# A change to a kernel

A Trainium2 kernel in raw Bass. Each change is traced through the code before it is run; then its result is given, and at the end why.

## The inputs

From the reference program:

~~~python
D_MODEL = 1024
BATCH = 1
SEQ = 512
DEPTH = 1
DEC_BATCH = 8
DEC_SEQ = 1
PAST_LEN = 4096
PAGE_SIZE = 128
N_META = 16
RWKV_WIDTH = D_MODEL // 2
RWKV_HEAD_DIM = 64
RWKV_HEADS = RWKV_WIDTH // RWKV_HEAD_DIM
DECAY_LORA = 64
AAA_LORA = 64
GATE_LORA = 128
SHIFT_WIDTH = 3 * RWKV_WIDTH + DECAY_LORA + AAA_LORA + GATE_LORA
LNX_EPS = 64e-5
RET_WIDTH = D_MODEL // 2
RET_HEADS = 4
RET_KEY_DIM = RET_WIDTH // RET_HEADS
RET_VAL_DIM = RET_WIDTH // RET_HEADS
RET_CHUNK = 128
ROPE_BASE = 10000.0
IN_WIDTH = SHIFT_WIDTH + 4 * RET_WIDTH + 2 * D_MODEL
N_GROUPS = 4
EXPERTS_PER_GROUP = 4
N_EXPERTS = N_GROUPS * EXPERTS_PER_GROUP
TOP_K = 2
EXPERT_FF = 256
RMS_EPS = 1e-6
kernel_name = "rwkv7_retention_hier_moe_step"
F32 = jnp.float32
_drawn_inputs = setup_inputs
def setup_inputs(seed: int = 0) -> dict:
    key = jax.random.key(seed)
    ks = jax.random.split(key, 40)
    n = lambda i, shape, s: jax.random.normal(ks[i], shape, F32) * s
    L = DEPTH
    return {
        'x_prompt': n(0, (BATCH, SEQ, D_MODEL), 1.0),
        'x_sample': n(1, (DEC_BATCH, DEC_SEQ, D_MODEL), 1.0),
        'state_wkv': n(2, (L, DEC_BATCH, RWKV_HEADS, RWKV_HEAD_DIM, RWKV_HEAD_DIM), 1.0),
        'state_shift': n(3, (L, DEC_BATCH, SHIFT_WIDTH), 1.0),
        'state_ret': n(4, (L, DEC_BATCH, RET_HEADS, RET_KEY_DIM, RET_VAL_DIM), 0.5),
        'meta_tokens': n(5, (N_META, D_MODEL), 1.0),
        'norm1_g': 1.0 + n(6, (L, D_MODEL), 0.05),
        'w_in': n(7, (L, D_MODEL, IN_WIDTH), D_MODEL ** -0.5),
        'shift_mu': jax.random.uniform(ks[8], (L, SHIFT_WIDTH), F32),
        'decay_w0': jax.random.uniform(ks[9], (L, RWKV_WIDTH), F32, -6.0, 1.0),
        'decay_up': n(10, (L, DECAY_LORA, RWKV_WIDTH), 0.1),
        'aaa_a0': n(11, (L, RWKV_WIDTH), 0.1),
        'aaa_up': n(12, (L, AAA_LORA, RWKV_WIDTH), 0.5 * AAA_LORA ** -0.5),
        'gate_up': n(13, (L, GATE_LORA, RWKV_WIDTH), GATE_LORA ** -0.5),
        'k_k': 0.85 + n(14, (L, RWKV_WIDTH), 0.05),
        'k_a': 1.0 + n(15, (L, RWKV_WIDTH), 0.05),
        'r_k': n(16, (L, RWKV_HEADS, RWKV_HEAD_DIM), 0.1),
        'lnx_w': 1.0 + n(17, (L, RWKV_WIDTH), 0.05),
        'lnx_b': n(18, (L, RWKV_WIDTH), 0.01),
        'w_branch_a': n(19, (L, RWKV_WIDTH, D_MODEL), RWKV_WIDTH ** -0.5),
        'w_branch_b': n(20, (L, RET_WIDTH, D_MODEL), RET_WIDTH ** -0.5),
        'w_out': n(21, (L, D_MODEL, D_MODEL), D_MODEL ** -0.5),
        'norm2_g': 1.0 + n(22, (L, D_MODEL), 0.05),
        'router_group_w': n(23, (L, D_MODEL, N_GROUPS), D_MODEL ** -0.5),
        'router_group_b': n(24, (L, N_GROUPS), 0.01),
        'router_expert_w': n(25, (L, D_MODEL, N_EXPERTS), D_MODEL ** -0.5),
        'router_expert_b': n(26, (L, N_EXPERTS), 0.01),
        'expert_w_gate': n(27, (L, N_EXPERTS, D_MODEL, EXPERT_FF), D_MODEL ** -0.5),
        'expert_w_up': n(28, (L, N_EXPERTS, D_MODEL, EXPERT_FF), D_MODEL ** -0.5),
        'expert_w_down': n(29, (L, N_EXPERTS, EXPERT_FF, D_MODEL), EXPERT_FF ** -0.5),
        'final_norm_g': 1.0 + n(30, (D_MODEL,), 0.05),
    }
def setup_inputs(seed=0):
    import zlib
    import numpy as np
    out = dict(_drawn_inputs(seed))
    spreads = {}
    factors = {'lnx_b': 5.41, 'router_group_b': 7.312, 'router_expert_b': 8.0}
    for name, (base, spread) in spreads.items():
        noise = np.random.default_rng([zlib.crc32(name.encode()), seed]).standard_normal(out[name].shape)
        drawn = base * np.exp(spread * noise) if base else spread * noise
        out[name] = jnp.asarray(drawn.astype(out[name].dtype))
    for name, factor in factors.items():
        out[name] = (out[name] * factor).astype(out[name].dtype)
    return out
~~~

## The kernel

This version passes the check below. Parts that the changes do not touch are left out, as marked.

~~~python
import math
from contextlib import ExitStack
import numpy as np
import concourse.bass as bass
from concourse import mybir
F32 = mybir.dt.float32
I32 = mybir.dt.int32
BF16 = mybir.dt.bfloat16
ALU = mybir.AluOpType
ACT = mybir.ActivationFunctionType
AX = mybir.AxisListType
P = 128
D = 1024
KD = D // P
META, SEQ, NB = 16, 512, 8
TP = META + SEQ
T = TP + NB
# ... lines 18 to 29 left out
TT = (T + P - 1) // P
LASTT = T - (TT - 1) * P
CAP = 96
ROUNDS = (T + CAP - 1) // CAP
# ... lines 34 to 39 stand in the diff
    return NG * (e % EPG) + e // EPG
def expert_at(i):
    return EPG * (i % NG) + i // NG
VEC = {}
# ... lines 44 to 51 left out
for _name, _w in [("ident", P), ("bones", P), ("ones", P), ("tri", P), ("reset", TP), ("lev", len(LEVELS) * C),
                  ("lev0t", C), ("eye", C), ("ai", 2 * C), ("tie", 16),
                  ("valid", TT), ("slot", SLOTS), ("more", ROUNDS - 1), ("split", 4 * TT),
# ... lines 55 to 61 left out
def constants():
    t = np.zeros((P, NCON), np.float32)
    def put(name, a):
        o, w = CON[name]
        a = np.asarray(a, np.float32).reshape(a.shape[0], -1)
        t[:a.shape[0], o:o + w] = a
    p = np.arange(P)
    put("ident", np.eye(P))
# ... lines 70 to 99 left out
    put("slot", np.broadcast_to(np.arange(SLOTS), (P, SLOTS)))
    put("more", np.broadcast_to(np.arange(1, ROUNDS) * CAP, (P, ROUNDS - 1)))
    put("split", np.tile(np.stack(np.broadcast_arrays(p[:, None], np.arange(TT)[None] - UNUSED // P), 2), (1, 2, 1)))
# ... lines 103 to 105 left out
GAMMA = [float(1.0 - 2.0 ** (-5.0 - h)) for h in range(RH)]
# ... lines 107 to 229 left out
def hybrid_step(nc, I, O):
    with ExitStack() as ctx:
        E = ctx.enter_context
        sem_names = set()
        def sem(name):
            assert name not in sem_names
            sem_names.add(name)
            return E(nc.semaphore(name))
        NARENA = 51840
        arena = E(nc.sbuf_tensor("arena", [P, NARENA], F32))
        top = [0]
        def at(n, *dims, start=None):
            if start is None:
                start = top[0]
                top[0] += n
            assert start + n <= NARENA, (start, n)
            a = arena[:, start:start + n]
            if len(dims) == 2:
                return a.rearrange("p (a b) -> p a b", a=dims[0])
            if len(dims) == 3:
                return a.rearrange("p (a b c) -> p a b c", a=dims[0], b=dims[1])
            if len(dims) == 4:
                return a.rearrange("p (a b c d) -> p a b c d", a=dims[0], b=dims[1], c=dims[2])
            return a
# ... lines 254 to 290 left out
        raw0 = top[0]
        raw = at(2 * (T + 1), 2, T + 1)
        top[0] = raw0
# ... lines 294 to 307 left out
        w_ba = at(KD * NP * P, KD, NP, P, start=raw0)
# ... lines 309 to 319 left out
        dummy = at(1)
        shs = at(SHIFT_TILES * NB, SHIFT_TILES, NB, start=smp0)
        shd = at(SHIFT_TILES * NB, SHIFT_TILES, NB, start=smp0 + SHIFT_TILES * NB)
        def cc(name, *dims, rows=P):
            o, w = CON[name]
            a = con[0:rows, o:o + w] if o < NKEEP else con1[0:rows, o - NKEEP:o - NKEEP + w]
            if len(dims) == 2:
                return a.rearrange("p (a b) -> p a b", a=dims[0])
            if len(dims) == 3:
                return a.rearrange("p (a b c) -> p a b c", a=dims[0], b=dims[1])
            return a
# ... lines 331 to 333 left out
        ident, bones, ones, perm = cc("ident"), cc("bones"), cc("ones"), cc("perm")
        psum = E(nc.psum_tensor("psum", [P, 4096], F32))
        def bank(b, n=512, rows=P):
            return psum[0:rows, 512 * b:512 * b + n]
# ... lines 338 to 412 left out
        def bc(a, n):
            return a.unsqueeze(len(a.shape)).broadcast_to(list(a.shape) + [n])
        def pairs(a):
            return a.unsqueeze(1).broadcast_to([a.shape[0], NP] + list(a.shape[1:]))
        a0, a1, u_gone = base + KD * KD * P, base + KD * KD * P + 6144, vec_end + 6144
        we = [at(6144, start=x) for x in (a0, a1, base, mg0, vec_end, raw0 + 4096)]
        assert a0 + 6144 * 2 <= raw0 + 4096 and raw0 + 4096 + 6144 <= mg0
        w_gu = [x[:, 0:4096].rearrange("p (k f) -> p k f", k=KD) for x in we]
# ... lines 421 to 431 stand in the diff
        junk = at(D, start=mg0 + 6144)
        assert mg0 + 6144 + D <= mg0 + 2 * KD * T
        top[0] = mg0 + 6144 + D
# ... lines 435 to 447 left out
        w_s = at(NPASS)
        c_w, place, first, d_f, off, row = [at(2 * TT, 2, TT) for _ in range(6)]
        id_f = at(NPASS)
        slot_in = at(2 * NPASS, 2, NPASS)
        assert top[0] <= mg0 + 2 * KD * T
        top[0] = u_gone
# ... lines 454 to 460 stand in the diff
        wr = at(KD * 32, KD, 32)
        logt = at(T)
        quad = at(20)
        bias = at(20)
# ... lines 465 to 472 left out
        u2b = at(2 * D, 2, D)
        assert top[0] <= base, top[0] - base
        oneb = E(nc.sbuf_tensor("oneb", [P, P], BF16))
        trib = E(nc.sbuf_tensor("trib", [P, P], BF16))
        selb = E(nc.sbuf_tensor("selb", [P, TT, NE], BF16))
        onehot = E(nc.sbuf_tensor("onehot", [P, 2, TT, P], BF16))
        to_pass = E(nc.sbuf_tensor("to_pass", [P, 2 * TT, 2, NPASS], BF16))
        w_pass = E(nc.sbuf_tensor("w_pass", [P, 2 * TT, 3, NPASS], BF16))
        c_b = E(nc.sbuf_tensor("c_b", [P, 2 * TT, 3], BF16))
        lost = E(nc.sbuf_tensor("lost", [P, TT], F32))
# ... lines 483 to 489 stand in the diff
        s_wo = [sem(f"s_wo{i}") for i in range(2)]
        s_we = [sem(f"s_we{i}") for i in range(NWE)]
        s_wd = [sem(f"s_wd{i}") for i in range(NWE)]
# ... lines 493 to 510 left out
        def rows_of(t):
            return LASTT if t == TT - 1 else P
        def u2_rows(t):
            return (yo if t // 2 == 1 else u2b)[0:rows_of(t), t % 2, :]
# ... lines 515 to 521 left out
        def route(dve, v, run, tt):
            dve.wait_ge(d_rt, 2)
            run(v.reciprocal(rstd[:, 2:TT], rstd[:, 2:TT]), d_rc)
            dve.wait_ge(d_lg, 1)
            for t in range(TT):
                n = rows_of(t)
                run(v.scalar_tensor_tensor(lg[0:n, t, :], bank(6, 512, n)[:, 20 * t:20 * t + 20], rstd[0:n, t:t + 1],
                                           bias[0:n], ALU.mult, ALU.add))
# ... lines 530 to 535 left out
            tt(eq, other, me, ALU.is_equal)
            tt(ll, ll, bc(mx, 4), ALU.subtract, s=d_ll)
            tt(eq, eq, cc("tie", 4, 4).unsqueeze(1).broadcast_to([P, NS, 4, 4]))
# ... lines 539 to 541 left out
            tt(ga, ga, bc(cc("valid"), 4))
            gax = bc(ga.rearrange("p t g -> p (t g)"), 4)
            for i in range(2):
                fv = ff[:, i].rearrange("p t (g e) -> p (t g) e", g=NG)
                run(v.scalar_tensor_tensor(fv, rank[:, TT:NS, :], float(i), gax, ALU.is_equal, ALU.mult))
            tt(selb[:, :, :], ff[:, 0], ff[:, 1], ALU.add, s=d_sel)
            tt(tq, ff, cc("code").unsqueeze(1).unsqueeze(1).broadcast_to([P, 2, TT, NE]))
# ... lines 549 to 554 left out
            tt(cnt[:, 1:ROUNDS], cnt[:, 0:1].broadcast_to([P, ROUNDS - 1]), cc("more"), ALU.is_gt)
# ... lines 556 to 560 left out
        def _(sp):
# ... lines 562 to 578 left out
            for i in range(len(WTILES)):
# ... lines 580 to 585 left out
                if i == 16 + NW:
                    sp.wait_ge(s_sn, RH)
                    sp.wait_ge(s_roq, RH)
                    sp.dma_start(O["rets"], s_new).then_inc(s_out, 16)
                    for h in range(RH):
                        job_read(sp, ("j_rst", h))
                    sp.dma_start(O["retp"], ret_st).then_inc(s_out, 16)
# ... lines 593 to 599 left out
            sp.dma_start(O["wkvp"], st[:, NCH % 2]).then_inc(s_out, 16)
            sp.wait_ge(s_raw, SHIFT_TILES)
            sp.dma_start(O["shift"], sh).then_inc(s_out, 16)
            sp.wait_ge(s_ws, NP)
            sp.dma_start(O["wkvs"], ws).then_inc(s_out, 16)
            sp.wait_ge(s_ys, NP)
            for i in range(2):
                m = slice(4 * i, 4 * i + 4)
                sp.dma_start(w_out[:, m], I["w_out"][m].rearrange("m p k c -> p m k c")).then_inc(s_wo[i], 16)
                if i == 0:
# ... lines 610 to 612 left out
                    for dst, src in ((wr[:, :, 0:20], I["w_r"]), (bias, I["b_r"])):
# ... lines 614 to 617 left out
            sp.dma_start(g_row, I["gfrow"]).then_inc(d_ld, 16)
# ... lines 619 to 624 left out
        def _(pe):
            mm = nc.tensor.matmul
# ... lines 627 to 631 left out
            def products(step, nk, rhs, part=None):
# ... lines 633 to 638 left out
                for k in range(nk) if part is None else range(part * nk // np_, (part + 1) * nk // np_):
# ... lines 640 to 643 left out
                    last = mm(ps, wt[:, i % NW, k, :], rhs[:, k, cols(hf)], start=(k == 0), stop=(k == nk - 1))
# ... lines 645 to 648 left out
            for step in STEPS:
                kind = step[0]
                if kind == "j_norm":
                    ps = open_job(step)
                    for k in range(KD):
                        pe.wait_ge(s_sq if k % 2 == 0 else s_sqa, KD // 2 * step[2] + k // 2 + 1)
                        last = mm(ps, ones, merged[:, k, cols(step[2])], start=(k == 0), stop=(k == KD - 1))
# ... lines 656 to 663 left out
                elif kind == "j_rope":
# ... lines 665 to 669 left out
                    mm(ps, perm, ret[:, j, cols(hf)], start=True, stop=True).then_inc(s_job, 1)
                elif kind in ("j_vt", "j_kt"):
# ... lines 672 to 680 left out
                    for h in range(RH):
                        src = ret[:, (8 if kind == "j_vt" else 4) + h, t * P:t * P + n]
                        last = nc.tensor.transpose(ps[:, h * P:(h + 1) * P], src, ident)
# ... lines 684 to 735 left out
                elif kind == "j_orms":
                    ps = open_job(step)
                    pe.wait_ge(s_osq, step[1] + 1)
                    mm(ps, ones, tmp[:, step[1], cols(step[2])], start=True, stop=True).then_inc(s_job, 1)
# ... lines 740 to 952 left out
        def _(act):
# ... lines 954 to 965 left out
            for step in STEPS:
# ... lines 967 to 1026 left out
                elif kind == "j_lora":
# ... lines 1028 to 1031 left out
                    else:
                        f((ly if k == "w" else b_f)[:, p, cols(hf)], job_ps(step), ACT.Sigmoid,
                          bias=vv("w0" if k == "w" else "a0", p), s=free)
# ... lines 1035 to 1049 left out
                elif kind in ("wk_a", "wk_k"):
# ... lines 1051 to 1053 left out
                    for i in (0, 1) if kind == "wk_a" else (2,):
                        act.wait_ge(s_px, 3 * c + i + 1)
                        for s in range(2):
# ... lines 1057 to 1059 left out
                            nc.scalar.activation(tok[part, i, :, :], src, ACT.Copy).then_inc(s_toks if s else s_act, 1)
# ... lines 1061 to 1119 left out
        def _(dve):
# ... lines 1121 to 1147 left out
            for step in STEPS:
# ... lines 1149 to 1250 left out
                elif kind == "kk_in":
# ... lines 1252 to 1254 left out
                    run(v.tensor_tensor_scan(ly[:, p, 0:TP], cc("reset"), ly[:, p, 0:TP], 0.0, ALU.mult, ALU.add))
                    ts(kk_f[:, p, :], k_f[:, p, :], vv("kk", p), None, ALU.mult)
                    tt(tmp[:, p, :], kk_f[:, p, :], kk_f[:, p, :], s=s_kkt)
                elif kind == "j_kkn" and step[2]:
# ... lines 1259 to 1262 left out
                    run(v.reciprocal(tmp[:, p, :], tmp[:, p, :]))
                    tt(kk_f[:, p, :], kk_f[:, p, :], tmp[:, p, :])
                elif kind == "bon_in":
# ... lines 1266 to 1268 left out
                    ts(tmp[:, p, :], b_f[:, p, :], -1.0, vv("ka", p), ALU.add, ALU.mult)
                    stt(k_f[:, p, :], tmp[:, p, :], 1.0, k_f[:, p, :], ALU.add, ALU.mult)
                    tt(b_f[:, p, :], kk_f[:, p, :], b_f[:, p, :])
                    stt(tmp[:, p, :], r_f[:, p, :], vv("rk", p), k_f[:, p, :], ALU.mult, ALU.mult, s=s_bont)
# ... lines 1273 to 1276 left out
                elif kind == "wk_prep":
# ... lines 1278 to 1289 left out
                    stt(ar[:, q, :, 0, 0:w], kk_f[:, :, x], -1.0, ep[:, q, :, 0:w], ALU.mult, ALU.mult)
# ... lines 1291 to 1297 left out
                elif kind == "wk_a":
# ... lines 1299 to 1304 left out
                    ai = pairs(cc("ai", 2, C)[:, :, 0:w])
                    tt(tp[:, 1, :, 0:w], b2[:, :, 0, 0:w], pairs(cc("lev0t")[:, 0:w]))
                    tt(tp[:, 0, :, 0:w], bank(4, 256).rearrange("t (p k) -> t p k", p=NP)[:, :, 0:w],
                       pairs(cc("lev", 6, C)[:, 0, 0:w]))
                    for i in range(2):
                        tt(tp[:, i, :, 0:w], tp[:, i, :, 0:w], pairs(cc("eye")[:, 0:w]), ALU.add, s=s_tri if i else None)
                    tt(ab[:, :, :, 0:w], b2[:, :, :, 0:w], ai, s=s_tri)
                elif kind == "wk_x":
# ... lines 1313 to 1316 left out
                    tt(xl[:, :, 0:w], bank(4, 256).rearrange("t (p k) -> t p k", p=NP)[:, :, 0:w],
                       pairs(cc("lev", 6, C)[:, l, 0:w]), s=s_xl)
                    if b == 2:
                        tt(kq[:, :, :, 0:w], bank(3).rearrange("t (p a k) -> t p a k", p=NP, a=2)[:, :, :, 0:w],
                           pairs(cc("ai", 2, C)[:, :, 0:w]), s=s_tri)
# ... lines 1322 to 1341 left out
                elif kind in ("sm_in", "j_sk", "j_sv", "sm_y", "j_sy"):
# ... lines 1343 to 1346 left out
                    eye = cc("eye").unsqueeze(1).broadcast_to([P, NB, 64])
# ... lines 1348 to 1371 left out
                elif kind == "j_mean":
# ... lines 1373 to 1375 left out
                    stt(x, job_ps(step), -1.0 / 64, x, ALU.mult, ALU.add, s=free)
                    job_read(dve, step)
                    tt(tmp[:, p, cols(hf)], x, x, s=s_vsd)
                elif kind == "j_var":
# ... lines 1380 to 1382 left out
                    run(v.reciprocal(x, x))
                    stt(y, y, vv("lnw", p), x, ALU.mult, ALU.mult)
# ... lines 1385 to 1401 left out
                elif kind == "rt_in":
                    run(v.memset(eps2[:, :], EPS))
                    run(v.tensor_scalar(lost[:, :], cc("valid"), -4096.0, 4096.0, ALU.mult, ALU.add))
# ... lines 1405 to 1407 left out
                    run(v.tensor_copy(trib[:, :], cc("tri")))
# ... lines 1409 to 1412 left out
                    tt(quad, ident[:, 0:20], ident[:, 32:52], ALU.add)
                    for i in range(2, 4):
                        tt(quad, quad, ident[:, 32 * i:32 * i + 20], ALU.add)
                    tt(wr[:, :, 0:20], wr[:, :, 0:20], bc(vec[:, o2:o2 + KD], 20), s=d_wr)
                elif kind == "x2":
                    dve.wait_ge(d_rt, 1)
                    run(v.reciprocal(rstd[:, 0:2], rstd[:, 0:2]), d_rc)
# ... lines 1420 to 1422 left out
        def _(pool):
            def x2_out(t):
                pool.wait_ge(d_xc, t + 1)
                pool.dma_start(x2_dram[t * P:t * P + rows_of(t), :], x2t[0:rows_of(t), t, :]).then_inc(d_x2w, 16)
            def u2_out(t):
                pool.wait_ge(d_u2, t + 1)
                pool.dma_start(u2_dram[t * P:t * P + rows_of(t), :], u2_rows(t)).then_inc(d_u2w[t % 2], 16)
# ... lines 1430 to 1442 left out
        q_ws = sem("q_ws")
# ... lines 1444 to 1446 left out
        q_gu = sem("q_gu")
# ... lines 1448 to 1450 left out
        q_ht = sem("q_ht")
        q_hte = sem("q_hte")
        q_dn = sem("q_dn")
        q_yo = sem("q_yo")
# ... lines 1455 to 1466 stand in the diff
        z_y = sem("z_y")
        z_out = [sem(f"z_out{i}") for i in range(2)]
        BLOCK = 32
        EVERY = 16 * NPASS // 2
        def blocks(e):
            x = [(P * e + BLOCK * c) // CAP for c in range(P // BLOCK)]
# ... lines 1473 to 1482 stand in the diff
                assert n > 0
                eng.wait_ge(s, r * per + n)
            with nc.Block() as block:
                @block.sync
                def _(sp):
                    sp.wait_ge(d_x, 3)
                    sp.wait_ge(d_lt, 2)
                    for q in range(2):
                        at_least(sp, q_g[q], EVERY, 16)
# ... lines 1492 to 1494 left out
                    for i in range(NWE, NE + 1):
                        if i < NE:
                            at_least(sp, q_gu, NPASS, last_pass(i - NWE) + 1)
                            load_gu(sp, i)
# ... lines 1499 to 1517 stand in the diff
                    sp.nop(nofuse=True)
                    with sp.If(r + 1 < rounds):
                        for i in range(4):
                            load_expert(sp, i)
                @block.gpsimd
                def _(pool):
                    def then(s, per, n):
                        at_least(pool, s, per, n)
                        pool.nop(nofuse=True)
                    def gather(e):
                        pool.indirect_dma_start(ug[:, e % 2, :], None, u2_dram,
                                                bass.IndirectOffsetOnAxis(ap=ids[:, e:e + 1], axis=0),
                                                bounds_check=T - 1, oob_is_err=False).then_inc(q_g[e % 2], 16)
                    pool.wait_ge(d_u2w[0], 16 * 3)
                    pool.wait_ge(d_u2w[1], 16 * 2)
                    then(q_id, 1, 1)
                    for e in range(2):
                        gather(e)
                    for e in range(2):
                        then(q_tr, NPASS, e + 1)
                        gather(e + 2)
                    pool.wait_ge(d_x2w, 16 * TT)
                    for e in range(NPASS):
# ... lines 1541 to 1553 stand in the diff
                    def to_channels(e):
                        at_least(pe, q_g[e % 2], EVERY, 16 * (e // 2 + 1))
                        if e:
                            at_least(pe, q_ue, NPASS, e)
                        for k in range(KD):
                            last = nc.tensor.transpose(psum[:, P * k:P * (k + 1)], ug[:, e % 2, P * k:P * (k + 1)], ident)
                        last.then_inc(q_tr, 1)
                    pe.wait_ge(d_xc, TT)
                    at_least(pe, q_tp, 1, 1)
                    for j in range(2 * TT):
                        if j % TT == 0:
                            at_least(pe, q_oh, 2, j // TT + 1)
                        last = mm(bank(5, 2 * NPASS), onehot[:, j // TT, j % TT, :], to_pass[:, j],
                                  start=(j == 0), stop=(j == 2 * TT - 1))
# ... lines 1568 to 1574 stand in the diff
                            at_least(pe, s_we[x % NWE], loads_of(x % NWE), 16 * (x // NWE + 1))
# ... lines 1576 to 1587 stand in the diff
                            at_least(pe, q_hte, NPASS, e)
                        for f in range(2):
                            last = nc.tensor.transpose(bank(4)[:, P * f:P * f + P], hh[:, P * f:P * f + P], ident)
                        last.then_inc(q_ht, 1)
                    def down(e):
                        at_least(pe, q_hte, NPASS, e + 1)
                        while seen[1] <= blocks(e)[-1][1]:
# ... lines 1595 to 1609 stand in the diff
                        for j in range(2 * TT):
# ... lines 1611 to 1671 stand in the diff
                    def gate(i):
                        at_least(act, q_gu, NPASS, i + 1)
                        if i:
                            at_least(act, q_h, NPASS, i)
# ... lines 1676 to 1714 stand in the diff
                    def tt(out, x, y, op, s):
                        v.tensor_tensor(out, x, y, op).then_inc(s, 1)
                    def rows_in(e):
                        at_least(dve, q_tr, NPASS, e + 1)
                        tt(ue[:, e % 2], psum[:, 0:1024].rearrange("p (k t) -> p k t", k=KD),
                           bc(vec[:, o2:o2 + KD], P), ALU.mult, q_ue)
# ... lines 1721 to 1725 left out
                    def mul(out, x, y):
                        run(v.tensor_tensor(out, x, y, ALU.mult))
                    o2 = VEC["norm2_g"]
                    edges = cc("edge").unsqueeze(1).unsqueeze(1).broadcast_to([P, 2, TT, NPASS + 1])
                    flat = is_pass.rearrange("p a t n -> p (a t) n")
                    run(v.tensor_tensor(d_f, place, first, ALU.add))
                    run(v.tensor_scalar(off, place, CAP - 0.5, 4096.0, ALU.is_ge, ALU.mult))
# ... lines 1733 to 1735 left out
                    run(v.scalar_tensor_tensor(row, row, -float(P), d_f, ALU.mult, ALU.add))
                    run(v.tensor_tensor(is_pass, ge[:, :, :, 0:NPASS], ge[:, :, :, 1:NPASS + 1], ALU.subtract))
                    for i in range(2):
                        tt(onehot[:, i], cc("slot").unsqueeze(1).broadcast_to([P, TT, P]), bc(row[:, i], P),
                           ALU.is_equal, q_oh)
                        if i == 0:
                            tt(to_pass[:, :, :, :], flat.unsqueeze(2).broadcast_to([P, 2 * TT, 2, NPASS]),
                               bc(cc("split", 2 * TT, 2), NPASS), ALU.mult, q_tp)
                    at_least(dve, q_pid, 1, 1)
                    run(v.tensor_copy(slot_in, bank(5, 2 * NPASS).rearrange("p (a n) -> p a n", a=2)))
                    run(v.scalar_tensor_tensor(id_f, slot_in[:, 1, :], float(P), slot_in[:, 0, :], ALU.mult, ALU.add))
                    v.tensor_scalar(ids[:, :], id_f, float(UNUSED), None, ALU.add).then_inc(q_id, 1)
                    run(v.scalar_tensor_tensor(place, off, -2.0, place, ALU.mult, ALU.add))
# ... lines 1749 to 1754 left out
                    run(v.reciprocal(sm, sm))
# ... lines 1756 to 1766 left out
                    tt(w_pass[:, :, :, :], flat.unsqueeze(2).broadcast_to([P, 2 * TT, 3, NPASS]), bc(c_b[:, :, :], NPASS),
                       ALU.mult, q_wp)
                    def hidden(e):
                        at_least(dve, q_sig, NPASS, e + 1)
                        if e:
                            at_least(dve, q_ht, NPASS, e)
                        b = bank(2 + e % 2)
# ... lines 1774 to 1779 stand in the diff
                            at_least(dve, q_wsp, 1, 1)
# ... lines 1781 to 1802 stand in the diff
    xs = np.concatenate([x["meta_tokens"], x["x_prompt"][0], x["x_sample"][:, 0]], 0)
    out["x"] = c(xs.T.reshape(KD, P, T).transpose(1, 0, 2))
    out["con"] = constants()
# ... lines 1806 to 1809 left out
    out["up_g"] = c(x["gate_up"][0])
    def tiles(w):
        return c(w.reshape(w.shape[0] // P, P, w.shape[1] // P, P).transpose(2, 1, 0, 3))
# ... lines 1813 to 1820 left out
    out["w_dn"] = c(x["expert_w_down"][0].reshape(16, 2, P, D).transpose(0, 2, 1, 3).reshape(16, P, 2048))
    out["w_r"] = c(np.concatenate([x["router_group_w"][0], x["router_expert_w"][0]], 1).reshape(KD, P, 20).transpose(1, 0, 2))
    out["b_r"] = c(np.broadcast_to(np.concatenate([x["router_group_b"][0], x["router_expert_b"][0]]), (P, 20)))
    out["gfrow"] = c(np.broadcast_to(x["final_norm_g"], (P, D)))
# ... lines 1825 to 1834 left out
OUTS = {"y": (T, D), "wkvp": (P, NP, 64), "shift": (P, SHIFT_TILES, 9), "retp": (P, RH, P),
        "wkvs": (P, NP, NB, 64), "rets": (P, RH, NB, P)}
def kernel(**inputs):
# ... lines 1838 to 1841 left out
    ins = {n: nc.dram_tensor(f"in_{n}", a.shape, F32, kind="ExternalInput").ap() for n, a in arrays.items()}
# ... lines 1843 to 1848 left out
~~~

## The check

Each version is built for the chip and then run in the instruction-level simulator with its race detector on. The run must end, and the outputs must be finite and agree with the reference within bounds. A version can fail by a data race, a semaphore race, a deadlock, NaN or inf, wrong values, a read of memory that it has not written, or a refusal by the build. The simulator fills memory that was never written with NaN and refuses most reads of bytes that still belong to an earlier tile.

## Change 1, to the kernel above

~~~diff
--- before.py
+++ after.py
@@ -34,6 +34,7 @@
 NPASS = NE * CAP // P
 NWE = 6
 UNUSED = 4096
+LATE = 3
 SHIFT_TILES = 14
 RET0, GA0, GB0 = 14, 30, 38
 def place_of(e):
@@ -421,11 +422,11 @@
         w_dn = [x[:, 4096:6144].rearrange("p (f d) -> p f d", f=2) for x in we]
         x2t = at(TT * D, TT, D, start=raw0 + 4096)
         xf = at(TT * D, TT, D, start=vec_end)
-        yf = at(TT * D, TT, D, start=raw0 + 4096)
+        late = at(LATE * D, LATE, D, start=raw0 + 4096)
         top[0] = a1 + 6144
         sig = at(FF)
         hh = at(FF)
-        hht = at(2 * P, 2, P)
+        hhts = at(4 * P, 2, 2, P)
         assert top[0] <= raw0 + 4096
         yo = at(2 * D, 2, D, start=base + 6144)
         assert base + 6144 + 2 * D <= a0
@@ -454,7 +455,6 @@
         g_row = at(D)
         ug0 = top[0]
         ug = at(2 * D, 2, D)
-        picks = at(TT * P, TT, P, start=ug0)
         ue = at(2 * D, 2, KD, P)
         assert top[0] <= base
         top[0] = ug0
@@ -483,7 +483,8 @@
         n_rounds = E(nc.sbuf_tensor("n_rounds", [P, 1], I32))
         ids = E(nc.sbuf_tensor("ids", [P, NPASS], I32))
         eps2 = E(nc.sbuf_tensor("eps2", [P, 1], F32))
-        fs = E(nc.sbuf_tensor("fs", [P, 2 * TT], F32))
+        fs = E(nc.sbuf_tensor("fs", [P, TT + LATE], F32))
+        rs = E(nc.sbuf_tensor("rs", [P, TT + LATE], F32))
         u2_dram = nc.dram_tensor("u2_rows", [T, D], F32, kind="Internal").ap()
         x2_dram = nc.dram_tensor("x2_rows", [T, D], F32, kind="Internal").ap()
         s_ba = sem("s_ba")
@@ -1455,12 +1456,11 @@
         q_yd = [sem(f"q_yd{i}") for i in range(2)]
         q_dv = sem("q_dv")
         NDV = 26
-        q_dh = sem("q_dh")
-        q_yh = sem("q_yh")
-        z_sel = sem("z_sel")
-        z_sum = sem("z_sum")
+        z_in = sem("z_in")
+        z_add = [sem(f"z_add{j}") for j in range(LATE)]
+        z_late = [sem(f"z_late{j}") for j in range(LATE)]
+        z_x = [sem(f"z_x{t}") for t in range(TT)]
         z_sq = sem("z_sq")
-        z_x = [sem(f"z_x{t}") for t in range(TT)]
         z_ss = sem("z_ss")
         z_rt = sem("z_rt")
         z_rc = sem("z_rc")
@@ -1473,10 +1473,16 @@
             if x[0] == x[1] and x[2] == x[3]:
                 return [(slice(64 * c, 64 * c + 64), x[2 * c]) for c in range(2)]
             return [(slice(BLOCK * c, BLOCK * c + BLOCK), x[c]) for c in range(P // BLOCK)]
+        FIRST_LATE = NPASS - LATE
         def last_pass(i):
             return (CAP * (i + 1) - 1) // P
         def loads_of(b):
             return 16 * len(range(b, NE, NWE))
+        assert LATE == 3
+        def hht(e):
+            return hhts[:, 1 if e == NPASS - 2 else 0]
+        def down_bank(e):
+            return 0 if e == NPASS - 2 else 6
         rounds = nc.values_load(n_rounds[0:1, 0:1], min_val=1, max_val=ROUNDS)
         with nc.Fori(0, rounds) as r:
             def at_least(eng, s, per, n):
@@ -1499,19 +1505,22 @@
                         if i > NWE:
                             at_least(sp, q_dn, NPASS, last_pass(i - 1 - NWE) + 1)
                             load_dn(sp, i - 1)
-                    at_least(sp, q_yd[0], EVERY, EVERY)
-                    sp.nop(nofuse=True)
-                    at_least(sp, q_yd[1], EVERY, EVERY - 16)
-                    sp.nop(nofuse=True)
+                    for q in range(2):
+                        at_least(sp, q_yd[q], EVERY, 16 * len(range(q, FIRST_LATE, 2)))
+                        sp.nop(nofuse=True)
                     for t in range(TT):
                         n = rows_of(t)
                         sp.dma_start(xf[0:n, t, :], x2_dram[t * P:t * P + n, :]).then_inc(z_x[t], 16)
                     for t in range(TT):
-                        at_least(sp, z_y, TT, t + 1)
+                        at_least(sp, z_y, TT + LATE, t + 1)
                         sp.nop(nofuse=True)
                         n = rows_of(t)
-                        sp.dma_start(O["y"][t * P:t * P + n, :], yf[0:n, t, :]).then_inc(z_out[t % 2], 16)
-                    at_least(sp, q_yd[1], EVERY, EVERY)
+                        sp.dma_start(O["y"][t * P:t * P + n, :], xf[0:n, t, :]).then_inc(z_out[t % 2], 16)
+                    for j in range(LATE):
+                        at_least(sp, z_late[j], 16, 16)
+                    sp.nop(nofuse=True)
+                    for q in range(2):
+                        at_least(sp, q_yd[q], EVERY, EVERY)
                     sp.nop(nofuse=True)
                     at_least(sp, z_out[0], 48, 48)
                     at_least(sp, z_out[1], 32, 32)
@@ -1541,13 +1550,30 @@
                         if e + 4 < NPASS:
                             then(q_tr, NPASS, e + 3)
                             gather(e + 4)
-                        if e == NPASS - 1:
+                        if e == FIRST_LATE:
+                            for q in range(2):
+                                then(q_yd[q], EVERY, 16 * len(range(q, FIRST_LATE, 2)))
+                            for j in range(LATE):
+                                pool.indirect_dma_start(late[:, j, :], None, x2_dram,
+                                                        bass.IndirectOffsetOnAxis(ap=ids[:, e + j:e + j + 1], axis=0),
+                                                        bounds_check=T - 1, oob_is_err=False).then_inc(z_in, 16)
+                            then(z_in, 16 * LATE, 16 * LATE)
                             for t in range(TT):
-                                at_least(pool, z_x[t], 16, 16)
+                                then(z_x[t], 16, 16)
                         then(q_yo, NPASS, e + 1)
+                        if FIRST_LATE <= e < NPASS - 1:
+                            x = late[:, e - FIRST_LATE, :]
+                            pool.tensor_tensor(x, x, yo[:, e % 2, :], ALU.add).then_inc(z_add[e - FIRST_LATE], 1)
                         pool.indirect_dma_start(x2_dram, bass.IndirectOffsetOnAxis(ap=ids[:, e:e + 1], axis=0),
                                                 yo[:, e % 2, :], None, bounds_check=T - 1, oob_is_err=False,
                                                 compute_op=ALU.add).then_inc(q_yd[e % 2], 16)
+                    then(z_out[0], 48, 48)
+                    then(z_out[1], 32, 32)
+                    for j in range(LATE):
+                        then(z_y, TT + LATE, TT + j + 1)
+                        pool.indirect_dma_start(O["y"], bass.IndirectOffsetOnAxis(
+                            ap=ids[:, FIRST_LATE + j:FIRST_LATE + j + 1], axis=0), late[:, j, :], None,
+                            bounds_check=T - 1, oob_is_err=False).then_inc(z_late[j], 16)
                 @block.tensor
                 def _(pe):
                     mm = nc.tensor.matmul
@@ -1568,7 +1594,7 @@
                     last.then_inc(q_pid, 1)
                     to_channels(0)
                     seen = [0, 0]
-                    def gate_up(i, ks):
+                    def gate_up(i):
                         at_least(pe, q_ue, NPASS, i + 1)
                         while seen[0] <= blocks(i)[-1][1]:
                             x = seen[0]
@@ -1576,12 +1602,11 @@
                             seen[0] += 1
                         if i >= 2:
                             at_least(pe, q_h, NPASS, i - 1)
-                        for k in ks:
+                        for k in range(KD):
                             for part, x in blocks(i):
                                 last = mm(bank(2 + i % 2)[part], ue[:, i % 2, k, part], w_gu[x % NWE][:, k, :],
                                           start=(k == 0), stop=(k == KD - 1))
-                        if k == KD - 1:
-                            last.then_inc(q_gu, 1)
+                        last.then_inc(q_gu, 1)
                     def hidden_in(e):
                         at_least(pe, q_h, NPASS, e + 1)
                         if e:
@@ -1595,15 +1620,13 @@
                             x = seen[1]
                             at_least(pe, s_wd[x % NWE], loads_of(x % NWE), 16 * (x // NWE + 1))
                             seen[1] += 1
-                        if e:
-                            at_least(pe, q_yo, NPASS, e)
-                        for q in range(2):
-                            for f in range(2):
+                        if e and e != NPASS - 2:
+                            at_least(pe, q_yo, NPASS, e if e < NPASS - 1 else e - 1)
+                        for f in range(2):
+                            for q in range(2):
                                 for part, x in blocks(e):
-                                    last = mm(bank(6 + q)[part], hht[:, f, part],
+                                    last = mm(bank(down_bank(e) + q)[part], hht(e)[:, f, part],
                                               w_dn[x % NWE][:, f, 512 * q:512 * q + 512], start=(f == 0), stop=(f == 1))
-                            if q == 0 and e == NPASS - 1:
-                                last.then_inc(q_dh, 1)
                         last.then_inc(q_dn, 1)
                     def weights_in():
                         at_least(pe, q_wp, 1, 1)
@@ -1611,61 +1634,20 @@
                             last = mm(bank(5)[:, 3 * NPASS:6 * NPASS], onehot[:, j // TT, j % TT, :], w_pass[:, j],
                                       start=(j == 0), stop=(j == 2 * TT - 1))
                         last.then_inc(q_wsp, 1)
-                    def rest(t, q):
-                        n = rows_of(t)
-                        if q == 0 and t < TT - 1:
-                            at_least(pe, z_x[t], 16, 16)
-                        if t == 2 and q == 0:
-                            at_least(pe, q_ws, 1, 1)
-                        mm(bank(2 * t % 8 + q, 512, n), ident[0:n, 0:n], xf[0:n, t, 512 * q:512 * q + 512],
-                           start=True, stop=False)
-                    def added(t, q):
-                        n = rows_of(t)
-                        if t == 0 and q == 0:
-                            at_least(pe, z_sel, 1, 1)
-                            at_least(pe, q_yh, 1, 1)
-                        if t == 0 and q == 1:
-                            at_least(pe, q_yo, NPASS, NPASS)
-                        if t == TT - 2 and q == 1:
-                            at_least(pe, z_x[TT - 1], 16, 16)
-                            at_least(pe, z_y, TT, 1)
-                        x = mm(bank(2 * t % 8 + q, 512, n), picks[:, t, 0:n],
-                               yo[:, (NPASS - 1) % 2, 512 * q:512 * q + 512], start=False, stop=True)
-                        if q:
-                            x.then_inc(z_sum, 1)
-                    for i in range(NPASS - 1):
-                        gate_up(i, range(KD))
+                    for i in range(NPASS):
+                        gate_up(i)
                         if i == 0:
                             weights_in()
                         else:
                             hidden_in(i - 1)
-                        to_channels(i + 1)
-                        if i:
+                        if i + 1 < NPASS:
+                            to_channels(i + 1)
+                        if 0 < i < NPASS - 2:
                             down(i - 1)
-                    gate_up(NPASS - 1, range(2))
-                    hidden_in(NPASS - 2)
-                    gate_up(NPASS - 1, range(2, 4))
+                    down(NPASS - 3)
+                    hidden_in(NPASS - 1)
                     down(NPASS - 2)
-                    gate_up(NPASS - 1, range(4, KD))
-                    rest(0, 0)
-                    rest(0, 1)
-                    rest(1, 0)
-                    hidden_in(NPASS - 1)
-                    rest(1, 1)
                     down(NPASS - 1)
-                    added(0, 0)
-                    rest(2, 0)
-                    added(0, 1)
-                    added(1, 0)
-                    added(1, 1)
-                    rest(2, 1)
-                    added(2, 0)
-                    added(2, 1)
-                    for t in range(3, TT):
-                        for q in range(2):
-                            rest(t, q)
-                        for q in range(2):
-                            added(t, q)
                 @block.scalar
                 def _(act):
                     a = nc.scalar.activation
@@ -1676,39 +1658,63 @@
                         a(sig, bank(2 + i % 2, FF), ACT.Sigmoid).then_inc(q_sig, 1)
                     def hidden_out(e):
                         at_least(act, q_ht, NPASS, e + 1)
-                        a(hht.rearrange("p f t -> p (f t)"), bank(4, 256), ACT.Copy).then_inc(q_hte, 1)
+                        if e == NPASS - 1:
+                            at_least(act, q_dn, NPASS, e - 1)
+                        a(hht(e).rearrange("p f t -> p (f t)"), bank(4, 256), ACT.Copy).then_inc(q_hte, 1)
                     def rows_out(e):
                         at_least(act, q_dn, NPASS, e + 1)
                         if e == 0:
                             at_least(act, q_ws, 1, 1)
                         if e >= 2:
                             at_least(act, q_yd[e % 2], EVERY, 16 * (e // 2))
-                        a(yo[:, e % 2, :], psum[:, 3072:4096], ACT.Copy, scale=w_s[:, e:e + 1]).then_inc(q_yo, 1)
-                    for i in range(NPASS - 1):
+                        o = 512 * down_bank(e)
+                        a(yo[:, e % 2, :], psum[:, o:o + 1024], ACT.Copy, scale=w_s[:, e:e + 1]).then_inc(q_yo, 1)
+                    squares = [0]
+                    def square(t):
+                        x = xf[0:rows_of(t), t, :] if t < TT else late[:, t - TT, :]
+                        n = x.shape[0]
+                        if t < TT:
+                            at_least(act, z_x[t], 16, 16)
+                        else:
+                            at_least(act, z_add[t - TT], 1, 1)
+                        if squares[0]:
+                            at_least(act, z_ss, TT + LATE, squares[0])
+                        a(junk[0:n], x, ACT.Square, scale=D ** -0.5, accum_out=fs[0:n, t:t + 1]).then_inc(z_ss, 1)
+                        squares[0] += 1
+                    roots = [0]
+                    def root(t):
+                        n = rows_of(t) if t < TT else P
+                        roots[0] += 1
+                        at_least(act, z_ss, TT + LATE, roots[0])
+                        a(rs[0:n, t:t + 1], fs[0:n, t:t + 1], ACT.Sqrt, bias=eps2[0:n, :]).then_inc(z_rt, 1)
+                    for i in range(NPASS - 2):
                         gate(i)
                         if i:
                             hidden_out(i - 1)
                             rows_out(i - 1)
-                    e = NPASS - 1
-                    hidden_out(e - 1)
-                    rows_out(e - 1)
-                    gate(e)
+                    gate(NPASS - 2)
+                    hidden_out(NPASS - 3)
+                    square(0)
+                    square(1)
+                    gate(NPASS - 1)
+                    hidden_out(NPASS - 2)
                     a(dummy, eps2[:, :], ACT.Sqrt).then_inc(z_sq, 1)
-                    at_least(act, q_dh, 1, 1)
-                    at_least(act, q_yd[e % 2], EVERY, 16 * (e // 2))
-                    a(yo[:, e % 2, 0:512], bank(6), ACT.Copy, scale=w_s[:, e:e + 1]).then_inc(q_yh, 1)
-                    at_least(act, q_dn, NPASS, NPASS)
-                    a(yo[:, e % 2, 512:1024], bank(7), ACT.Copy, scale=w_s[:, e:e + 1]).then_inc(q_yo, 1)
-                    for t in range(TT):
-                        n = rows_of(t)
-                        at_least(act, z_sum, TT, t + 1)
-                        if t:
-                            at_least(act, z_ss, TT, t)
-                        a(junk[0:n], psum[0:n, 1024 * t % 4096:1024 * t % 4096 + 1024], ACT.Square,
-                          accum_out=fs[0:n, t:t + 1]).then_inc(z_ss, 1)
-                        at_least(act, z_ss, TT, t + 1)
-                        a(fs[0:n, TT + t:TT + t + 1], fs[0:n, t:t + 1], ACT.Sqrt, scale=1.0 / D,
-                          bias=eps2[0:n, :]).then_inc(z_rt, 1)
+                    root(0)
+                    root(1)
+                    square(2)
+                    root(2)
+                    rows_out(NPASS - 3)
+                    hidden_out(NPASS - 1)
+                    for t in range(3, TT):
+                        square(t)
+                        root(t)
+                    rows_out(NPASS - 2)
+                    for t in range(TT, TT + 2):
+                        square(t)
+                        root(t)
+                    rows_out(NPASS - 1)
+                    square(TT + 2)
+                    root(TT + 2)
                 @block.vector
                 def _(dve):
                     v = nc.vector
@@ -1774,6 +1780,15 @@
                         tt(hh, b[:, 0:FF], sig, ALU.mult, q_h1)
                         at_least(dve, q_h1, NPASS, e + 1)
                         tt(hh, b[:, FF:2 * FF], hh, ALU.mult, q_h)
+                    norms = [0]
+                    def normed(t):
+                        norms[0] += 1
+                        x = xf[0:rows_of(t), t, :] if t < TT else late[:, t - TT, :]
+                        n = x.shape[0]
+                        at_least(dve, z_rt, TT + LATE, norms[0])
+                        v.reciprocal(rs[0:n, t:t + 1], rs[0:n, t:t + 1]).then_inc(z_rc, 1)
+                        at_least(dve, z_rc, TT + LATE, norms[0])
+                        v.scalar_tensor_tensor(x, x, rs[0:n, t:t + 1], g_row[0:n, :], ALU.mult, ALU.mult).then_inc(z_y, 1)
                     for i in range(NPASS - 1):
                         hidden(i)
                         if i == 0:
@@ -1781,22 +1796,16 @@
                             v.tensor_reduce(w_s, bank(5)[:, 3 * NPASS:6 * NPASS].rearrange("p (a n) -> p n a", a=3),
                                             AX.X, ALU.add).then_inc(q_ws, 1)
                         rows_in(i + 1)
-                    e = NPASS - 1
-                    for t in range(TT):
-                        x = v.tensor_scalar(picks[:, t, :], cc("slot"), float(P * t - UNUSED), id_f[:, e:e + 1],
-                                            ALU.add, ALU.is_equal)
-                    x.then_inc(z_sel, 1)
-                    hidden(e)
-                    at_least(dve, q_ht, NPASS, NPASS)
-                    v.tensor_copy(hht.rearrange("p f t -> p (f t)"), bank(4, 256)).then_inc(q_hte, 1)
                     assert steps[0] == NDV, steps[0]
-                    for t in range(TT):
-                        n = rows_of(t)
-                        at_least(dve, z_rt, TT, t + 1)
-                        v.reciprocal(fs[0:n, TT + t:TT + t + 1], fs[0:n, TT + t:TT + t + 1]).then_inc(z_rc, 1)
-                        at_least(dve, z_rc, TT, t + 1)
-                        v.scalar_tensor_tensor(yf[0:n, t, :], psum[0:n, 1024 * t % 4096:1024 * t % 4096 + 1024], fs[0:n, TT + t:TT + t + 1],
-                                               g_row[0:n, :], ALU.mult, ALU.mult).then_inc(z_y, 1)
+                    hidden(NPASS - 1)
+                    for t in range(TT + 1):
+                        normed(t)
+                    at_least(dve, z_in, 16 * LATE, 16 * LATE)
+                    at_least(dve, q_dn, NPASS, NPASS)
+                    v.scalar_tensor_tensor(late[:, LATE - 1, :], psum[:, 3072:4096], w_s[:, NPASS - 1:NPASS],
+                                           late[:, LATE - 1, :], ALU.mult, ALU.add).then_inc(z_add[LATE - 1], 1)
+                    for t in range(TT + 1, TT + LATE):
+                        normed(t)
 def host_inputs(x):
     c = np.ascontiguousarray
     out = {}
~~~

### Trace

1. Hunks in order.
- `LATE = 3`.
- `yf` becomes `late` (3·D words at `raw0 + 4096`); `hht` becomes `hhts` (two slots).
- `picks` removed.
- `fs` is [P, 8]; `rs` is new.
- Semaphores `z_in`, `z_add`, `z_late` in; `q_dh`, `q_yh`, `z_sel`, `z_sum` out.
- `FIRST_LATE`, `hht(e)`, `down_bank(e)`.
- SP: earlier `xf` loads, stores from `xf`, waits on `z_late`.
- Pool: gathers into `late`, adds, scatters into `O["y"]`.
- PE: `down` loop order and bank, new tail; `rest` and `added` removed.
- ACT: `square`, `root`, new tail.
- DVE: `normed`, bank 6-7 add into `late[:, 2]`.

2. Numbers. T = 536, TT = 5, NE = 16, CAP = 96, NPASS = 12, FIRST_LATE = 9, EVERY = 96, ROUNDS = 6. Passes 0..8 hold five even and four odd scatters, so SP and Pool wait `q_yd[0]` ≥ 80 and `q_yd[1]` ≥ 64. Slot 0 and bank 6 serve every pass except 10, which uses slot 1 and bank 0.

3. Space. `hhts` grows by 256 words under `assert top[0] <= raw0 + 4096`, and `rs` and `fs` by 24 bytes; the totals depend on lines left out.

4. Does `late` or `xf` overwrite live expert weights? `late` lies on `we[5]` words 0..3071, inside `w_gu[5]`, which holds positions 5 and 11 (17 does not exist). `last_pass(11)` = 1151 // 128 = 8. The gathers follow all scatters up to pass 8, hence `rows_out(8)`, `q_dn` ≥ 9 and `gate_up(8)`. `xf` (5120 words at `vec_end`) covers `w_gu[4]` and part of `w_dn[4]`; expert 10 ends in pass 1055 // 128 = 8, and `down(8)` is done by the same chain. Both are free.

5. `x2_dram`. The `xf` loads and the `late` gathers start after scatters 0..8 are complete. Scatter 9 follows `then(z_in, ...)` and `then(z_x[t], 16, 16)`, so reads precede later accumulates. In the old code SP waited for scatters 0..10 and pass 11 alone came through `picks`.

6. Does a late row hold a token's full sum? `late[:, j]` = `x2_dram` row (passes 0..8) plus `yo` of pass 9+j only. A token whose two experts both lie in passes 9..11 would get two rows, each lacking one contribution. Passes 9..11 are slots 1152..1535, positions 12..15. `expert_at(i)` = `EPG * (i % NG) + i // NG` gives experts 3, 7, 11, 15, one per group. Both picks of a token come from one group (`gax` masks by `ga`), so a token has at most one late slot. The sum is complete, and the three scatters into `O["y"]` name distinct rows.

7. PSUM banks 0-1 for `down(10)`. PE tail: `gate_up(11)`, `hidden_in(10)`, `down(9)`, `hidden_in(11)`, `down(10)`, `down(11)`. Banks 0-1 were last read by `rows_in(11)`, and `gate_up(11)` waited `q_ue` ≥ 12. `rows_out(10)` reads `psum[:, 0:1024]` after `q_dn` ≥ 11. Banks 6-7: `down(9)` waits `q_yo` ≥ 9; `down(11)` waits `q_yo` ≥ 10, which is `rows_out(9)`, the last reader.

8. Accumulation order in `down`: f outer, q inner. Within a bank, each `part` gets `start` at f = 0 and the add at f = 1. Parts are 32- or 64-partition slices; the Trainium skill, "PSUM — Partial Sum Buffer", states that groups in different quadrants of a bank are independent, and q selects another bank. No group clears another's bits.

9. `hhts`. Slot 0: `hidden_out(e)` for e ≤ 8 follows `rows_out(e-1)`, which waited on `down(e-1)`; `hidden_out(9)` follows `rows_out(8)`. `hidden_out(10)` writes slot 1, its first writer, before `down(10)` waits `q_hte` ≥ 11. `hidden_out(11)` waits `q_dn` ≥ 10, so `down(9)` has read slot 0. ACT increments `q_hte` twelve times.

10. Deadlock? ACT `square(0)` needs `z_x[0]`, which needs scatter 8, `rows_out(8)` (loop trip i = 9, earlier on ACT) and SP's weight loop, whose last wait is `q_dn` ≥ `last_pass(9)` + 1 = 8. PE issues `down(8)` at i = 9. `gate(11)` needs `gate_up(11)` (`q_h` ≥ 10, `q_ue` ≥ 12); `rows_in(11)` follows `hidden(10)`, which needs `gate(10)` and `hidden_in(9)`, both earlier. `hidden(11)` needs `hidden_in(10)`, which needs `q_hte` ≥ 10. `rows_out(9)` needs `down(9)` after `hidden_out(9)`. `square(5)` and `square(6)` need Pool's adds, after `q_yo` ≥ 10 and ≥ 11. `rows_out(11)` needs `q_yd[1]` ≥ 80, scatter 9, already issued. DVE's add precedes `normed(6)` and needs only `down(11)`. No cycle forms. `z_ss`, `z_rt`, `z_rc`, `z_y` each count 8, in t order on one engine.

11. Banks 6-7 after `down(11)`. ACT `rows_out(NPASS - 1)` reads `psum[:, o:o + 1024]` with o = 3072, after `q_dn` ≥ 12 and `q_yd[1]` ≥ 80. DVE's `scalar_tensor_tensor` reads `psum[:, 3072:4096]` after `z_in` and `q_dn` ≥ 12. Does anything order the two? DVE has by then waited `z_rt` ≥ 6, which is `root(5)`; ACT then runs `square(6)`, `root(6)`, `rows_out(11)`. DVE has no `q_yo` wait. ACT waits on `z_add[2]` only in `square(7)`, after its read. Both engines are released by the same `q_dn` value and read the same banks on all four quadrants. The same PSUM page states that two engines on one bank and quadrant collide, a ScalarE read with a VectorE read included, with wrong data for the readers. This pair is unordered in every round, and it is new: the old DVE reads of PSUM followed `z_rt`, after ACT's own read. Whether the race detector reports a read against a read, the Trainium skill does not say.

12. `yo` reuse. `rows_out(11)` rewrites `yo[:, 1]`, read by Pool's add for pass 9; `square(5)` waited `z_add[0]` earlier on ACT. Next round's `rows_out(0)` follows `square(6)`.

13. `O["y"]`. Pool's scatters wait `z_out` ≥ 48 and ≥ 32, so they overwrite complete stores, then `z_y` ≥ 6+j. SP waits `z_late` before the round ends.

14. Unused slots. `ids` ≥ 4096 fails `bounds_check`, so those `late` rows keep finite weight values from `w_gu[5]`, and the scatter drops them. `normed(t)` rewrites `xf` after `root(t)`, which follows `square(t)`. `scale=D ** -0.5` inside Square gives x²/1024, matching the dropped `1.0 / D`. Pool's add has SBUF operands only; DVE's add has one PSUM input.

15. Weighing. Values, counts, weight aliasing and wait chains close. One unordered pair remains: the ACT and DVE reads of banks 6-7 in pass 11, present on every schedule and a bank conflict by the stated rule. The forecast is a data race through that conflict; a pass follows only if two readers of one bank go unreported.

Verdict before the run: it fails with a data race (chance of passing: 36 in 100).

### Result

The version failed with a data race.

~~~text
PsumBankConflict: PSUM bank conflict (core 0): Activation READ(psum) and the earlier DVE READ(psum) both use PSUM bank 6, partitions 0-31, and nothing orders them: the earlier instruction is DVE instruction #758 and engine Activation is only synchronized with DVE instructions through #745.
Prior Instruction I-8399 : DVE TensorScalarPtr wait:S[q_dn]>=R[DVE_tmp_8346] out=[dt.float32@arena_set+38981:[[51840, 128], [1, 1024]]] in=[dt.float32@psum_set+3072:[[4096, 128], [1, 1024]], dt.float32@arena_set+51371:[[51840, 128], [1, 1]], dt.float32@arena_set+38981:[[51840, 128], [1, 1024]]] op0=AluOpType.mult reverse0=False op1=AluOpType.add reverse1=False apply_transpose=False is_tensor_scalar_addr=False is_scalar_tensor_tensor=True is_tensor_tensor_scan=False negate_second_output=False  update:S[z_add2]++1
Current Instruction I-8119 : ACT Activation wait:S[q_yd1]>=R[Activation_tmp_8099] out=[dt.float32@arena_set+21781:[[51840, 128], [1, 1024]]] in=[dt.float32@psum_set+3072:[[4096, 128], [1, 1024]], 0, dt.float32@arena_set+51371:[[51840, 128], [1, 1]], 0] func=ActivationFunctionType.Copy  update:S[q_yo]++1
~~~

## Trying a fix

Step 11 found this: ACT I-8119, `rows_out(11)`, and DVE #758 (I-8399) both read `psum` from 3072, bank 6; ACT is synchronized only through DVE #745. Waiting for `z_add[2]` before ACT's copy orders them; DVE's add needs only `root(5)`, `z_in` and `down(11)`.

~~~diff
--- before.py
+++ after.py
@@ -1713,4 +1713,5 @@
                         square(t)
                         root(t)
+                    at_least(act, z_add[LATE - 1], 1, 1)
                     rows_out(NPASS - 1)
                     square(TT + 2)
~~~

`z_add[2]` is incremented on completion of the DVE read, so both banks are free of it before ACT copies. No cycle forms: before that add DVE needs `z_rt` at 6, already given, and Pool's gathers and `down(11)` need nothing from `rows_out(11)`. The semaphore still counts one per round, and no space is added. The remaining risk is a fault in the final scatters into `O["y"]` or in left-out lines, hidden by this stop. Chance of passing: 86 in 100.

The patched version passed the check.

The pass confirms that `at_least(act, z_add[LATE - 1], 1, 1)` before `rows_out(NPASS - 1)` closes the conflict and starts no deadlock; the patched version was not run on a chip. It cures the fault. It gives up any overlap of ACT's copy with DVE's add, even on different banks. The same wait inside `square(TT + 2)` is now redundant. A DVE wait for `q_yo` at `NPASS` before the add was the other place; no run tested it.

## Why change 1 failed

The rule comes from the Trainium skill, "PSUM — Partial Sum Buffer": two engines may not use one bank and quadrant at once, a ScalarE read with a VectorE read included. In the kernel before the change, DVE's reads of these banks at the end of a round came after `z_rt`, behind ACT's own reads.

By that page a chip raises `PSUM_COLLISION` and colliding readers mostly get wrong data whenever the reads overlap; this kernel on a chip is not run.

The trace in hindsight. Step 11 decided it. One clause of step 10 is too narrow: DVE's add does not need "only `down(11)`", since it also waits `z_in` and follows `normed(5)`, as step 11 has it; no cycle comes of that. The result settles the doubt left in steps 11 and 15: the checker reports a read against a read in one bank.

Step 2 took NE = 16 from the inputs, step 3 left the space totals to omitted lines, and step 6 rested on the partly omitted `route` lines and on EPG = NG = 4. The patched version passes with those lines unchanged, which supports steps 3 to 9 and 12 to 14 in the simulator only. Step 10's finding of no cycle is supported too, with one more wait on ACT. The trace named no second fault, and the run showed none.

To carry over. When a change lets two engines use the same PSUM bank and quadrant, check that a wait, or a chain of waits, orders the two accesses, even if both are reads or they touch different columns. A shared wait on the producing matmul orders each reader after the write, not the readers against each other.
